# A change to a kernel

A Trainium2 kernel in Tile. Each change is traced through the code before it is run; then its result is given, and at the end why.

## The inputs

From the reference program:

~~~python
D_MODEL = 1024
BATCH = 1
SEQ = 512
DEPTH = 1
GRID_W = 64
CTX_LEN = 256
N_HEADS = 8
HEAD_DIM = 128
D_GDN = N_HEADS * HEAD_DIM
CONV_K = 5
GDN_CHUNK = 64
SGU_GROUPS = 8
SGU_GROUP_DIM = 128
D_SGU = SGU_GROUPS * SGU_GROUP_DIM
SGU_CHUNK = 128
ROWS_PER_CHUNK = SGU_CHUNK // GRID_W
N_EXPERT_GROUPS = 4
EXPERTS_PER_GROUP = 8
N_EXPERTS = N_EXPERT_GROUPS * EXPERTS_PER_GROUP
TOP_K = 2
D_EXPERT = 256
N_MOD = 6
EPS = 1e-6
COL_BETA = 3 * D_GDN
COL_A = COL_BETA + 2 * N_HEADS
COL_Z = COL_A + 2 * N_HEADS
COL_U = COL_Z + D_GDN
COL_V = COL_U + D_SGU
COL_GATE = COL_V + D_SGU
D_IN = COL_GATE + 2 * D_MODEL
kernel_name = 'hybrid_gdn_sgu_hmoe_dit_block'
~~~

The reference program's inputs, by name, type and shape:

~~~text
x: float32 [1, 512, 1024]
c: float32 [1, 1024]
ctx: float32 [1, 256, 1024]
c_ctx: float32 [1024]
ada_w: float32 [1, 1024, 6144]
ada_b: float32 [1, 6144]
norm_mix_g: float32 [1, 1024]
w_in: float32 [1, 1024, 8224]
conv_w: float32 [1, 5, 3072]
a_log: float32 [1, 2, 8]
dt_bias: float32 [1, 2, 8]
gdn_norm_g: float32 [1, 128]
sgu_ln_g: float32 [1, 1024]
sgu_ln_b: float32 [1, 1024]
sgu_w: float32 [1, 8, 128, 128]
sgu_b: float32 [1, 8, 128]
w_branch_a: float32 [1, 1024, 1024]
w_branch_b: float32 [1, 1024, 1024]
w_out: float32 [1, 1024, 1024]
norm_ffn_g: float32 [1, 1024]
router_group_w: float32 [1, 1024, 4]
router_group_b: float32 [1, 4]
router_expert_w: float32 [1, 1024, 32]
router_expert_b: float32 [1, 32]
expert_w1: float32 [1, 32, 1024, 256]
expert_w3: float32 [1, 32, 1024, 256]
expert_w2: float32 [1, 32, 256, 1024]
final_norm_g: float32 [1024]
~~~

## The kernel

This version passes the check below. Parts that the changes do not touch are left out, as marked.

~~~python
from contextlib import ExitStack
import numpy as np
import concourse.bass as bass
import concourse.tile as tile
from concourse import bass_utils, mybir
from concourse import bacc as _bacc
from concourse._compat import with_exitstack
F32 = mybir.dt.float32
F32R = mybir.dt.float32r
I32 = mybir.dt.int32
U32 = mybir.dt.uint32
AF = mybir.ActivationFunctionType
ALU = mybir.AluOpType
PSUM = bass.MemoryType.PSUM
DRAM = bass.MemoryType.DRAM
MUL, ADD, SUB = ALU.mult, ALU.add, ALU.subtract
D = 1024
KT = 8
T = 512
# ... lines 20 to 22 left out
NCC, NLC = 2, 4
NCH = NCC + NLC
NM, NML = 2 * NCH, 2 * NLC
CAP = 128
NS, NB, NW = 5, 15, 5
NR = 32 - NS
# ... lines 29 to 34 stand in the diff
    shape = list(ap.shape)
    idx = [slice(None)] * len(shape)
    idx.insert(axis, None)
    shape.insert(axis, n)
    return ap[tuple(idx)].to_broadcast(shape)
class K:
    def __init__(self, ctx, tc, I, O):
        self.ctx, self.tc, self.nc, self.I, self.O = ctx, tc, tc.nc, I, O
        self.q = 0
        self.chain, self.cpos, self.pace_of = [], 0, 4
    def pool(self, name, bufs=1, space=None, es=None):
        kw = {} if space is None else {"space": space}
        return (es or self.ctx).enter_context(self.tc.tile_pool(name=name, bufs=bufs, **kw))
    def mm3(self, ps, wh, wl, xh, xl, kts=KT, first=True, last=True):
        mm = lambda *a, **k: self.pace(self.nc.tensor.matmul(*a, **k))
        for kt in range(kts):
            mm(ps, wh(kt), xh(kt), start=first and kt == 0, stop=False)
# ... lines 52 to 58 stand in the diff
                               reason="order")
    def pace(self, mm):
        g = int(self.cpos // self.pace_of) - self.LAG
        self.cpos += 1
        if 0 <= g < len(self.chain):
            self.tc.add_manual_dep(mm.ins, self.chain[g].name,
                                   mybir.DependencyInfo(mybir.DependencyClass.NoSync, mybir.DependencyReason.DATA),
                                   reason="scan first")
        return mm
    def consts(self):
        nc, I = self.nc, self.I
        c, k = self.c, self.k
        self.ident = c.tile([128, 128], F32, name="ident")
        nc.gpsimd.memset(self.ident, 0.0)
        nc.gpsimd.affine_select(out=self.ident, in_=self.ident, compare_op=ALU.not_equal, fill=1.0,
# ... lines 74 to 77 left out
        nc.gpsimd.affine_select(out=self.mup, in_=self.ones, compare_op=ALU.is_ge, fill=0.0, base=0,
                                pattern=[[1, 128]], channel_multiplier=-1)
        self.mdn = c.tile([128, 128], F32, name="mdn")
        nc.gpsimd.affine_select(out=self.mdn, in_=self.ones, compare_op=ALU.is_ge, fill=0.0, base=0,
# ... lines 82 to 91 left out
    def split(self, hi, lo, src, lo_eng=None):
        nc = self.nc
        a = nc.scalar.copy(hi, src)
        b = (lo_eng or nc.vector).tensor_tensor(lo, src, hi.bitcast(F32), op=SUB)
# ... lines 96 to 103 left out
    def ada_end(self, r, ps, pool):
        nc = self.nc
        sb = pool.tile([128, 512], F32, tag="stage", bufs=2, name="ada_sb")
        self.ada_op = nc.scalar.copy(sb, ps)
        pt = self.ps.tile([128, 4, 128], F32, tag="wx", bufs=2, name="ada_pt")
        for j in range(4):
            nc.tensor.transpose(pt[:, j, :], sb[:, 128 * j:128 * j + 128], self.ident)
# ... lines 111 to 126 left out
    def rms_rows(self, xt, n, pool, pfx):
        nc = self.nc
        ps = self.ps.tile([128, 512], F32, tag="ms", bufs=2, name=pfx + "ss")
        acc = pool.tile([128, n], F32, name=pfx + "sum")
        for kt in range(KT):
            sq = acc if kt == 0 else pool.tile([128, n], F32, tag=pfx + "sq", bufs=3, name=pfx + "sq")
            nc.scalar.activation(sq, xt[:, kt, :], AF.Square)
            if kt:
                nc.vector.tensor_tensor(acc, acc, sq, op=ADD)
        nc.tensor.matmul(ps[:, :n], self.ones, acc, start=True, stop=True)
        r = pool.tile([128, n], F32, tag=pfx + "rstd", name=pfx + "rstd")
        nc.scalar.activation(r, ps[:, :n], AF.Sqrt, scale=1.0 / D, bias=self.eps[:, 0:1])
        nc.vector.reciprocal(r, r)
        return r
    def modulate(self, kt, xt, sc, sh, hi, lo, n, pool, pfx, dve, lo_eng):
# ... lines 142 to 145 left out
        else:
            nc.scalar.activation(h, xt[:, kt, :], AF.Identity, scale=sc[:, kt:kt + 1], bias=sh[:, kt:kt + 1])
        return self.split(hi[:, kt, :], lo[:, kt, :], h, lo_eng)
    def start(self):
        nc, I, c = self.nc, self.I, self.c
        es = ExitStack()
# ... lines 152 to 160 left out
        ps = self.ps.tile([128, 512], F32, tag="wx", bufs=2, name="ada_ps0")
# ... lines 162 to 170 left out
        for t, r in zip((ct, xt), rs):
# ... lines 172 to 176 left out
        for k in range(2):
            s = c.tile([128, KT], F32, name=f"sc{k}")
            op = nc.vector.scalar_tensor_tensor(s, m[:, k, 8:16], 1.0, self.gmix, op0=ADD, op1=MUL)
            scs.append(s)
        self.first = [(self.ada_op, op)]
        for kt in range(KT):
            self.modulate(kt, ct, scs[1], m[:, 1, 0:8], self.chi, self.clo, TC, sp, "c", True, nc.gpsimd)
            ops = self.modulate(kt, xt, scs[0], m[:, 0, 0:8], self.xhi, self.xlo, T, sp, "x", kt % 4 == 3, nc.vector)
            if kt == 0:
                self.first.append(ops)
        es.close()
    def wtile(self, src, n=128):
# ... lines 189 to 191 left out
        nc.sync.dma_start(raw, src)
        self.q += 1
        ops = self.split(wh, wl, raw, nc.gpsimd if self.q % 3 == 0 else nc.vector)
        if self.q <= 2:
            for op, first in zip(ops, self.first[self.q - 1]):
                self.after(op, first)
        return (lambda kt: wh[:, kt, :]), (lambda kt: wl[:, kt, :])
    def proj_x(self, w, ps, hi=None, lo=None):
# ... lines 200 to 204 left out
    def gates(self):
        nc, c = self.nc, self.c
        es = ExitStack()
# ... lines 208 to 210 left out
        pc = self.psc.tile([128, 256], F32, tag="wc", name="ba_c")
        self.proj_c(w, pc[0:48])
        self.proj_x(w, px[0:48])
        raw = gp.tile([48, TC + T], F32, name="ba_raw")
        nc.scalar.copy(raw[:, :TC], pc[0:48])
        nc.scalar.copy(raw[:, TC:], px[0:48])
        pt = self.ps.tile([128, NCH, 32], F32, tag="ms", bufs=2, name="ba_t")
        for n in range(NCH):
            nc.tensor.matmul(pt[:, n, :], raw[0:32, 128 * n:128 * n + 128], self.ident[0:32, 0:32], start=True, stop=True)
# ... lines 220 to 222 left out
        nc.vector.tensor_tensor(by_n(a), cols(0), bc(self.dtb, 1, NCH), op=ADD)
# ... lines 224 to 231 left out
        nc.scalar.activation(e, ab, AF.Exp, scale=-1.0)
# ... lines 233 to 250 left out
        nc.vector.tensor_tensor(g, sp, bc(na, 2, NCH), op=MUL)
        M = NP * NM
        gg = g.rearrange("p x n h -> p (x n h)")
        pg = self.ps.tile([128, 2, M], F32, tag="ms", bufs=2, name="pg")
        pl = self.ps.tile([128, 2 * M], F32, tag="ms", bufs=2, name="pl")
# ... lines 256 to 267 left out
        dl = gp.tile([128, 2, M], F32, name="dl")
        nc.vector.tensor_tensor(dl, pl.rearrange("p (d m) -> p d m", d=2), Gf, op=SUB)
        self.bdec = tile(c, "bdec")
        nc.scalar.activation(flat(self.bdec), dl, AF.Exp)
# ... lines 272 to 275 left out
        for i, t in enumerate((Gf, flat(eG))):
            pr = self.ps.tile([M, 2, 128], F32, tag="ms", bufs=2, name="pr")
            for k in range(2):
                nc.tensor.transpose(pr[:, k, :], t[:, k], self.ident)
            rs = gp.tile([M, 2, 128], F32, tag="rs", bufs=2, name="rs")
            nc.scalar.copy(rs, pr)
            nc.sync.dma_start(self.rowsd[i].rearrange("k m t -> m k t"), rs)
        es.close()
    def rows(self, i, k, q, m0):
        return bc(self.rowsd[i, k, NM * q + m0:NM * q + NM].rearrange("m t -> (m t)"), 0, 128)
    def conv(self, ps, n, ct, out, eng=None):
# ... lines 287 to 290 left out
        nc.scalar.activation(acc[:, :n], ps[:, :n], AF.Copy, scale=w(2))
# ... lines 292 to 296 left out
    def pair_front(self, q):
        nc, P, O, F = self.nc, self.hq[q % 2], self.hp, self.fp
# ... lines 299 to 302 left out
        gr = F.tile([128, 2, NM, 128], F32, tag="gr", name="gr")
        for d in range(2):
            nc.sync.dma_start(gr[:, d].rearrange("p m t -> p (m t)"), self.rows(0, d, q, 0))
        for d in range(2):
            nc.gpsimd.tensor_tensor(gr[:, d], gr[:, d], bc(self.G[:, d, q], 2, 128), op=SUB)
        E = gr[:, 1]
        nc.vector.tensor_tensor(E, gr[:, 0], gr[:, 1], op=ALU.min)
        nc.scalar.activation(E, E, AF.Exp)
        for kind, base in (("k", 8), ("v", 16), ("q", 0)):
            t = by_head({"k": kT, "q": qT, "v": vt}[kind])
            for h in range(2):
                ct = base + 2 * q + h
                w = self.wtile(self.I["win"][ct])
                if kind != "q":
                    pc = self.psc.tile([128, 256], F32, tag="wc", name="pc")
                    self.proj_c(w, pc)
                px = self.ps.tile([128, 512], F32, tag="wx", bufs=2, name="px")
                self.proj_x(w, px)
                if kind != "q":
                    self.conv(pc, TC, ct, t[:, 0:NCC, h, :])
# ... lines 323 to 326 left out
            if kind == "k":
                X, n1, cf = self.k_side(P, q, kT, gr, E)
            if kind == "v":
                for g in range(0, NM, 4):
                    pt = self.ps.tile([128, 4, 128], F32, tag="ms", bufs=2, name="ptv")
                    for j in range(4):
                        nc.tensor.transpose(pt[:, j, :], vt[:, g + j], self.ident)
                    nc.vector.tensor_tensor(vt[:, g:g + 4], pt, bc(n1[:, g:g + 4], 2, 128), op=MUL)
        Tm = self.inverse(q, gr[:, 0], X)
        ktok = O.tile([128, NM, 128], F32, tag="ktok", name="ktok")
        for g in range(0, NM, 4):
            pt = self.ps.tile([128, 4, 128], F32, tag="ms", bufs=2, name="pt")
            for j in range(4):
                nc.tensor.transpose(pt[:, j, :], kT[:, g + j], self.ident)
            nc.vector.tensor_copy(ktok[:, g:g + 4], pt)
        qd = O.tile([128, 2, NML, 128], F32, tag="qd", name="qd")
# ... lines 343 to 345 left out
        sq = O.tile([128, 2, NML, 128], F32, tag="S", name="sq")
        nc.scalar.activation(sq[:, 0], qT, AF.Square)
        ps = self.ps.tile([128, NML], F32, tag="ms", bufs=2, name="pss")
        for j in range(NML):
            nc.tensor.matmul(ps[:, j:j + 1], sq[:, 0, j, :], self.ones[:, 0:1], start=True, stop=True)
        cq = P.tile([128, NML], F32, tag="cq", name="cq")
        nc.vector.tensor_scalar(cq, ps, EPS, 128.0 * EPS, op0=ADD, op1=MUL)
        S = O.tile([128, 2, NML, 128], F32, tag="S", name="S")
        for g in range(0, NML, 4):
            pq = self.ps.tile([128, 4, 128], F32, tag="ms", bufs=2, name="pq")
# ... lines 356 to 358 left out
        nc.gpsimd.tensor_tensor(S[:, 1], S[:, 0], bc(self.mdn, 1, NML), op=MUL)
        nc.gpsimd.tensor_tensor(S[:, 0], S[:, 0], bc(self.mup, 1, NML), op=MUL)
        return dict(q=q, kT=kT, qd=qd, ktok=ktok, vtok=vt, T=Tm, S=S, cq=cq, cf=cf, st=[None, None])
    def k_side(self, P, q, kT, gr, E):
        nc = self.nc
        ss = P.tile([128, NM], F32, tag="ssk", name="ssk")
        for g in range(0, NM, 4):
            pt = self.ps.tile([128, 4, 128], F32, tag="ms", bufs=2, name="pks")
# ... lines 367 to 371 left out
        nc.scalar.activation(n1, ss, AF.Sqrt, bias=self.eps[:, 0:1])
        nc.vector.tensor_scalar(ss, ss, EPS, None, op0=ADD)
# ... lines 374 to 385 left out
            pk = self.ps.tile([128, 4, 128], F32, tag="ms", bufs=2, name="pk")
# ... lines 387 to 421 left out
    def inverse(self, q, L, td):
        nc = self.nc
        U = self.Tm[q % 2]
# ... lines 425 to 441 left out
        pq = self.ps.tile([128, NM, 32], F32, tag="ms", bufs=2, name="pqt")
# ... lines 443 to 450 left out
        pu = self.ps.tile([128, NM, 32], F32, tag="ms", bufs=2, name="pun")
# ... lines 452 to 457 left out
        put = self.ps.tile([128, NM, 32], F32, tag="ms", bufs=2, name="put")
# ... lines 459 to 472 left out
            pq = self.ps.tile([128, 8, 64], F32, tag="ms", bufs=2, name="pqh")
# ... lines 474 to 480 left out
            pu = self.ps.tile([128, 8, 64], F32, tag="ms", bufs=2, name="puh")
# ... lines 482 to 490 left out
    def scan_step(self, c, step, d):
# ... lines 492 to 498 left out
        ms = [2 * n, 2 * n + 1]
        hops = []
        pc = self.psc.tile([128, 2, 2, 128], F32, tag=f"ch{d}", bufs=1, name="pch")
# ... lines 502 to 515 left out
            i = nc.tensor.matmul(pv[:, h], c["T"][:, d, m, :], R[:, h], start=True, stop=True)
        hops.append(i.ins)
        ns = None
        if not last:
# ... lines 520 to 525 left out
            ns = P.tile([128, 2, 128], F32, tag=f"st{d}", bufs=2, name="ns")
# ... lines 527 to 558 left out
    def pair_out(self, c):
# ... lines 560 to 565 left out
        for g in range(2):
            sq = self.psc.tile([128, 4, 128], F32, tag="po", name="osq")
# ... lines 568 to 573 left out
        nc.gpsimd.tensor_tensor(o, o, bc(r, 2, 128), op=MUL)
# ... lines 575 to 589 left out
    def col_tile(self, tile_i, dst, func, scale=1.0):
# ... lines 591 to 595 left out
        nc.scalar.activation(t, px, func, scale=scale)
# ... lines 597 to 608 left out
    def sgu(self, bp, mp):
        nc, I = self.nc, self.I
# ... lines 611 to 623 left out
        for j in range(8):
# ... lines 625 to 627 left out
            for n in range(4):
                nc.tensor.transpose(pt[:, n, :], t[:, 128 * n:128 * n + 128], self.ident)
            nc.scalar.copy(v[:, j], pt)
            for n in range(4):
                nc.vector.bn_stats(st[:, n, j, :], v[:, j, n, :])
        for g in range(2):
            pr = self.ps.tile([128, 4, 128], F32, tag="ms", bufs=2, name="prs")
# ... lines 635 to 644 left out
        for n in range(4):
            nc.vector.tensor_scalar(v[:, :, n, :], v[:, :, n, :], mv[:, n, 0:1], rs[:, n:n + 1], op0=SUB, op1=MUL)
        for g in range(8):
            next(ada), next(ada)
            u = self.col_tile(TU + g, None, AF.Gelu_apprx_tanh)
            pm = self.ps.tile([128, 4, 128], F32, tag="ms", bufs=2, name="pmx")
# ... lines 651 to 653 left out
            nc.vector.scalar_tensor_tensor(t.rearrange("p (n q) -> p n q", n=4), pm, lng[:, g:g + 1],
                                           bc(t2[:, g, :], 1, 4), op0=MUL, op1=ADD)
# ... lines 656 to 658 left out
    def load_split(self, srcs, pool):
# ... lines 660 to 662 left out
        for k, src in enumerate(srcs):
            y = pool.tile([128, T], F32, tag="yl", bufs=2, name="yl")
            nc.scalar.dma_start(y, src)
            self.split(hi[:, k], lo[:, k], y)
        return hi, lo
    def branch(self, j, gate, wsrc, hi, lo, pool):
        nc = self.nc
        sg = pool.tile([128, 512], F32, tag="gv", bufs=2, name="sg")
        nc.sync.dma_start(sg, self.gd[gate])
# ... lines 672 to 676 left out
    def col_row(self, name, col, pool, rpool=None):
        nc = self.nc
        pt = self.ps.tile([8, 128], F32, tag="ms", bufs=2, name="pcr")
        nc.tensor.transpose(pt, col, self.ident)
        sb = pool.tile([8, 128], F32, tag="crs", bufs=2, name="crs")
        nc.scalar.copy(sb, pt)
        d = self.dp.tile([8, 128], F32, name=name + "d")
        nc.sync.dma_start(d, sb)
        row = (rpool or pool).tile([128, D], F32, name=name)
        nc.sync.dma_start(row, bc(d.rearrange("k p -> (k p)"), 0, 128))
        return row
    def load_wo(self, pool):
        nc = self.nc
        self.wo = []
        for kt in range(KT):
# ... lines 692 to 696 left out
            self.wo.append((wh, wl))
    def tail_rows(self, pool):
        nc, I = self.nc, self.I
# ... lines 700 to 709 left out
        nc.scalar.dma_start(br, bc(I["br"], 0, 128))
        w3 = pool.tile([128, KT, 36], F32, name="w3")
        nc.gpsimd.tensor_tensor(w3, wr, bc(self.mods[1][:, 0, 8:16], 2, 36), op=MUL)
        nc.gpsimd.tensor_tensor(wr, wr, bc(sc, 2, 36), op=MUL)
        pl = self.ps.tile([128, 36], F32, tag="ms", bufs=2, name="plc")
# ... lines 715 to 718 left out
    def tail_mix(self, RM, R3):
        nc, I, c = self.nc, self.I, self.c
        es = ExitStack()
# ... lines 722 to 733 left out
        xs = [load(n) for n in range(3)]
        self.load_parts(self.ER)
        for n in range(4):
            x1 = xs[n] if n < 3 else load(n)
            for h in range(2):
                po = (psq if n % 2 else self.ps).tile([128, 512], F32, tag="wx", bufs=2, name="pwo")
                ts = slice(128 * n, 128 * n + 128)
                cs = slice(512 * h, 512 * h + 512)
# ... lines 742 to 745 left out
            nc.scalar.dma_start(self.x1d[128 * n:128 * n + 128], x1)
            xT = op.tile([128, KT, 128], F32, tag="xT", bufs=1, name="xT")
            for g in range(2):
                pt = self.ps.tile([128, 4, 128], F32, tag="ms", bufs=2, name="pht")
                for j in range(4):
                    k = 4 * g + j
                    nc.tensor.transpose(pt[:, j, :], x1[:, 128 * k:128 * k + 128], self.ident)
                if g:
                    nc.vector.tensor_copy(xT[:, 4 * g:4 * g + 4, :], pt)
                else:
                    nc.scalar.copy(xT[:, 4 * g:4 * g + 4, :], pt)
            pl = self.ps.tile([128, 36], F32, tag="ms", bufs=2, name="plg")
            for kt in range(KT):
                nc.tensor.matmul(pl, xT[:, kt, :], wr[:, kt, :], start=kt == 0, stop=kt == KT - 1)
            ss = op.tile([128, 2], F32, tag="ss2", bufs=2, name="ss2")
            sq = psq.tile([128, D], F32, tag="sq", bufs=1, name="sqx")
            nc.scalar.activation(sq, x1, AF.Square, accum_out=ss[:, 0:1])
            self.norm = nc.scalar.activation(ss[:, 1:2], ss[:, 0:1], AF.Sqrt, scale=1.0 / D, bias=self.eps[:, 0:1])
            nc.vector.reciprocal(ss[:, 1:2], ss[:, 1:2])
            nc.vector.scalar_tensor_tensor(lg[:, n, :], pl, ss[:, 1:2], br, op0=MUL, op1=ADD)
            nc.gpsimd.tensor_tensor(x1, x1, m4, op=MUL)
            nc.vector.scalar_tensor_tensor(x1, x1, ss[:, 1:2], m3, op0=MUL, op1=ADD)
# ... lines 768 to 771 left out
        self.xs = self.pool("xs")
        self.eh = self.pool("eh")
        self.er2 = self.pool("er2")
        self.xst = self.xs.tile([128, KT, 2 * T + 64], F32, name="xst")
        R3.close()
        nc.gpsimd.memset(self.xst[:, :, 2 * T:], 0.0)
        self.load_parts(self.ER + self.ER2 - 4)
        self.route(lg)
    def route_tiles(self):
# ... lines 781 to 793 left out
        self.row = ep.tile([128, 128], F32, name="row")
        self.iot(self.row, [[1, 128]])
    def first_max(self, p, w, tag, out=None):
# ... lines 797 to 799 left out
        nc.vector.tensor_reduce(mx, p, axis=mybir.AxisListType.X, op=ALU.max)
        eq = rp.tile([128, 4, n], F32, name=tag + "e")
        nc.vector.tensor_tensor(eq, p, bc(mx, 2, n), op=ALU.is_equal)
        nc.vector.tensor_tensor(eq, eq, bc(w, 1, 4), op=MUL)
        if out is None:
            out = rp.tile([128, 4], F32, name=tag + "i")
        nc.vector.tensor_reduce(out, eq, axis=mybir.AxisListType.X, op=ALU.max)
        return mx, out, eq
    def route(self, lg):
        nc, c = self.nc, self.c
        es = ExitStack()
        with self.tc.using_default_side("right"):
            rp = self.rp = self.pool("rp", es=es)
        self.psm = self.pool("psm2", space=PSUM)
        X = mybir.AxisListType.X
        BF = mybir.dt.bfloat16
        iot, w8, we, thr, row = self.iot, self.w8, self.we, self.thr, self.row
# ... lines 817 to 819 left out
        nc.vector.tensor_tensor(geq, geq, bc(gi, 2, 4), op=ALU.is_equal)
        t4 = ap.tile([128, 4, 4, 8], F32, name="t4")
        nc.vector.tensor_tensor(t4, le, bc(geq, 3, 8), op=MUL)
        li = ap.tile([128, 4, 8], F32, name="li")
        nc.vector.tensor_reduce(li, t4.rearrange("p n g e -> p n e g"), axis=X, op=ADD)
        ei = ap.tile([128, 2, 4], F32, name="ei")
        l1, i1, eq = self.first_max(li, w8, "a", ei[:, 0])
        nc.vector.tensor_tensor(eq, eq, bc(i1, 2, 8), op=ALU.is_equal)
        nc.vector.scalar_tensor_tensor(li, eq, -3.0e38, li, op0=MUL, op1=ADD)
        l2, _, _ = self.first_max(li, w8, "b", ei[:, 1])
        nc.vector.scalar_tensor_tensor(ei, bc(gi, 1, 2), 8.0, ei, op0=MUL, op1=ADD)
        e8 = ei.rearrange("p k n -> p (k n)")
        OH = ap.tile([128, 8, 32], BF, name="OH")
        nc.vector.tensor_tensor(OH, bc(we, 1, 8), bc(e8, 2, 32), op=ALU.is_equal)
        LT = ap.tile([128, 8, 32], BF, name="LT")
        nc.vector.tensor_tensor(LT, bc(e8, 2, 32), bc(we, 1, 8), op=ALU.is_gt)
        pr = self.ps.tile([128, 4, 32], F32, tag="ms", bufs=2, name="prk")
        for n in range(4):
            ops = [(self.onesb if j < n else self.lt, OH[:, 4 * k + j]) for k in range(2) for j in range(n + 1)]
            ops += [(self.onesb, LT[:, i]) for i in range(8)]
            for i, (a, b) in enumerate(ops):
                nc.tensor.matmul(pr[:, n, :], a, b, start=i == 0, stop=i == len(ops) - 1)
        slot = rp.tile([128, 2, 4, 32], F32, name="slot")
        nc.vector.tensor_tensor(slot, OH.rearrange("p (k n) e -> p k n e", k=2), bc(pr, 1, 2), op=MUL)
        pos = rp.tile([128, 2, 4], F32, name="pos")
        nc.vector.tensor_reduce(pos, slot, axis=X, op=ADD)
        pc = self.ps.tile([128, 2, 32], F32, tag="ms", bufs=2, name="pct")
        for k, t in ((0, LT), (1, OH)):
            for i in range(8):
                nc.tensor.matmul(pc[:, k], self.onesb, t[:, i], start=i == 0, stop=i == 7)
        nc.scalar.copy(self.off, pc[:, 0])
        nc.scalar.copy(self.count, pc[:, 1])
        p8 = pos.rearrange("p k n -> p (k n)")
        ge = rp.tile([128, 8, 9], F32, name="ge")
        nc.vector.tensor_tensor(ge, bc(p8, 2, 9), bc(thr, 1, 8), op=ALU.is_ge)
        r8 = rp.tile([128, 8], F32, name="r8")
        nc.vector.tensor_reduce(r8, ge[:, :, 1:8], axis=X, op=ADD)
        nc.vector.scalar_tensor_tensor(r8, r8, -128.0, p8, op0=MUL, op1=ADD)
        ohr = rp.tile([128, 8, 128], BF, name="ohr")
        for i in range(0, 8, 4):
            nc.vector.tensor_tensor(ohr[:, i:i + 4], bc(row, 1, 4), bc(r8[:, i:i + 4], 2, 128), op=ALU.is_equal)
        ohj = rp.tile([128, 8, 8], F32, name="ohj")
        nc.gpsimd.tensor_tensor(ohj, ge[:, :, 0:8], ge[:, :, 1:9], op=SUB)
        jt = rp.tile([128, 2, 8, 8], BF, name="jt")
        for o in range(2):
            nc.gpsimd.tensor_tensor(jt[:, o], ohj, bc(self.tokn[:, o], 2, 8), op=MUL)
        ptk = self.ps.tile([128, 2, 8], F32, tag="ms", bufs=2, name="ptk")
# ... lines 867 to 869 left out
        nc.vector.tensor_reduce(tkf, ptk.rearrange("p o j -> p j o"), axis=X, op=ADD)
# ... lines 871 to 873 left out
        self.after(nc.vector.tensor_scalar(win, self.off, 2.0 * T - 64, None, op0=ALU.min), self.last)
        nc.vector.tensor_copy(self.offi, win[0:1])
        eg = rp.tile([128, 4, 4], F32, name="eg")
        self.after(nc.vector.tensor_tensor(eg, gl, bc(gm, 2, 4), op=SUB), self.last)
        nc.scalar.activation(eg, eg, AF.Exp)
        pg = rp.tile([128, 4], F32, name="pg_")
        nc.vector.tensor_reduce(pg, eg, axis=X, op=ADD)
        e2 = rp.tile([128, 4], F32, name="e2")
        self.after(nc.vector.tensor_tensor(e2, l2, l1, op=SUB), self.last)
        nc.scalar.activation(e2, e2, AF.Exp)
        nc.vector.scalar_tensor_tensor(pg, e2, 1.0, pg, op0=ADD, op1=MUL)
        nc.vector.reciprocal(self.gate[:, 0, :], pg)
        nc.vector.tensor_tensor(self.gate[:, 1, :], self.gate[:, 0, :], e2, op=MUL)
        kk = rp.tile([128, NR], F32, name="kk")
        self.after(nc.vector.scalar_tensor_tensor(kk, self.count[:, NS:], 32.0, we[:, NS:], op0=MUL, op1=ADD), self.last)
        rel = rp.tile([128, NR, NR], BF, name="rel")
        nc.vector.tensor_tensor(rel, bc(kk, 1, NR), bc(kk, 2, NR), op=ALU.is_gt)
        rank = rp.tile([128, NR], F32, name="rank")
        nc.vector.tensor_reduce(rank, rel, axis=X, op=ADD)
        nc.vector.tensor_tensor(rel[0:1], bc(self.thrr[0:1], 2, NR), bc(rank[0:1], 1, NR), op=ALU.is_equal)
        trr = rp.tile([1, NR, NR], F32, name="trr")
        def by_rank(i, t):
            nc.vector.tensor_tensor(trr, rel[0:1], bc(t, 1, NR), op=MUL)
            by = rp.tile([1, NR], F32, tag="by", name="by")
            nc.vector.tensor_reduce(by, trr, axis=X, op=ADD)
            nc.vector.tensor_copy(self.byi[i], by)
        by_rank(0, self.ids[0:1])
        for j in range(8):
            if j % 2 == 0:
                two = self.eraw_tile("xg", True).rearrange("p (k d) -> p k d", k=2)
            xg = two[:, j % 2]
            gather = nc.gpsimd.indirect_dma_start(out=xg, out_offset=None, in_=self.h2d,
                                                  in_offset=bass.IndirectOffsetOnAxis(ap=tki[:, j:j + 1], axis=0))
            pt = self.psm.tile([128, 8, 128], F32, tag="p2", bufs=2, name="pxt")
            for k in range(KT):
                nc.tensor.transpose(pt[:, k, :], xg[:, 128 * k:128 * k + 128], self.ident)
            nc.scalar.copy(self.xst[:, 0:4, 128 * j:128 * j + 128], pt[:, 0:4])
            nc.vector.tensor_copy(self.xst[:, 4:8, 128 * j:128 * j + 128], pt[:, 4:8])
        end = rp.tile([1, 32], F32, name="end")
        nc.gpsimd.tensor_tensor(end, self.off[0:1], win[0:1], op=SUB)
# ... lines 914 to 923 left out
        nc.vector.tensor_scalar(ce[:, NS:], rank, float(NB), None, op0=ALU.min)
        nc.vector.tensor_tensor(ce[:, NS:], ce[:, NS:], rank, op=ADD)
        nc.vector.tensor_scalar(de[:, NS:], ce[:, NS:], 64.0, float(CAP * NS), op0=MUL, op1=ADD)
        nc.vector.tensor_scalar(ce, de, float(CAP), None, op0=ADD)
        self.after(nc.gpsimd.tensor_tensor(de, de, win, op=SUB), gather)
        dl = rp.tile([128, 2, 8], F32, name="dl")
        for i, t in enumerate((de, ce)):
            nc.gpsimd.tensor_tensor(slot.rearrange("p k n e -> p (k n) e"), OH, bc(t, 1, 8), op=MUL)
            d = nc.vector.tensor_reduce(dl[:, i], slot.rearrange("p k n e -> p (k n) e"), axis=X, op=ADD)
            self.after(d, self.last)
        yrow = rp.tile([128, 8], F32, name="yrow")
        nc.vector.tensor_tensor(yrow, p8, dl[:, 0], op=ADD)
        past = rp.tile([128, 8], F32, name="past")
        nc.vector.tensor_tensor(past, yrow, dl[:, 1], op=ALU.is_ge)
# ... lines 938 to 944 stand in the diff
        BF = mybir.dt.bfloat16
        self.onesb = c.tile([128, 128], BF, name="onesb")
        nc.gpsimd.memset(self.onesb, 1.0)
        self.lt = c.tile([128, 128], BF, name="lt")
        nc.gpsimd.affine_select(out=self.lt, in_=self.onesb, compare_op=ALU.is_gt, fill=0.0, base=0,
                                pattern=[[1, 128]], channel_multiplier=-1)
        self.tokn = c.tile([128, 2, 8], F32, name="tokn")
# ... lines 952 to 957 stand in the diff
        self.cnti = c.tile([1, 32], I32, name="cnti")
        self.mxi = c.tile([1, NS - 1], I32, name="mxi")
        self.byi = [c.tile([1, NR], I32, name=f"byi{i}") for i in range(3)]
        self.posi = c.tile([128, 8], I32, name="posi")
        self.tki = c.tile([128, 8], I32, name="tki")
        self.ysort = self.dp.tile([YROWS + 2 * T, D], F32, name="ysort")
    def define_rows(self):
        nc = self.nc
        v = self.ysort[:BASE].rearrange("(e s r) d -> s r e d", s=4, r=32)
        u = self.ysort[BASE:YROWS].rearrange("(e s r) d -> s r e d", s=2, r=32)
        w = self.ysort[YROWS:].rearrange("(e r) d -> e r d", r=128)
# ... lines 969 to 976 stand in the diff
            second = self.er2 and (i < self.ER + self.ER2 or i % (self.ER + self.ER2) >= self.ER) and i >= self.ER
        if second:
            return self.er2.tile([128, 2048], F32, tag="eraw2", bufs=self.ER2, name=name)
        return self.er.tile([128, 2048], F32, tag="eraw", bufs=self.ER, name=name)
    def units(self):
        big = [(NS + r,) for r in range(NW)]
        small = [(NS + r, NS + r + 1) for r in range(NW, NR, 2)]
        self.U = [(0,)] + [(e, e + 1) for e in range(1, NS, 2)]
        while big or small:
            self.U += big[:1] + small[:2]
            big, small = big[1:], small[2:]
        ins = lambda u: [(e, k) for e in self.U[u] for k in range(2)]
        outs = lambda u: [(e, 2) for e in self.U[u]]
# ... lines 990 to 996 stand in the diff
        while self.loaded < min(n, 96):
            e, k = self.LOADS[self.loaded]
            r = self.eraw_tile("eraw")
            if e < NS:
                nc.sync.dma_start(r, self.I["we"][e, k])
            else:
                if e not in self.eid:
                    self.eid[e] = nc.values_load(self.byi[0][0:1, e - NS:e - NS + 1], engines=(mybir.EngineType.SP,),
                                                 min_val=NS, max_val=31, skip_runtime_bounds_check_because="an expert")
                nc.sync.dma_start(r, self.I["we"][bass.ds(self.eid[e], 1), k].rearrange("o p f -> (o p) f"))
            self.eraw[e, k] = r
            self.loaded += 1
    def window(self, es, past=0):
        nc = self.nc
        n = 128 // len(es)
        xw = self.eh.tile([128, KT, 128], F32, tag="exw", bufs=2, name="exw")
        for i, e in enumerate(es):
            src = self.offi[0:1, e:e + 1] if e < NS else self.byi[1][0:1, e - NS:e - NS + 1]
            o = nc.values_load(src, engines=(mybir.EngineType.DVE,), min_val=0, max_val=2 * T - 64,
                               skip_runtime_bounds_check_because="the windows lie inside the tile")
            nc.vector.tensor_copy(xw[:, :, n * i:n * i + n], self.xst[:, :, bass.ds(o + past, n)])
        return xw
    def unit_in(self, es, w, xw):
        nc, ew = self.nc, self.ew
        n = 128 // len(es)
        p13 = self.ps.tile([128, 512], F32, tag="wx", bufs=2, name="p13")
        for kt in range(KT):
            for i in range(len(es)):
                r = slice(n * i, n * i + n)
                kw = {} if n == 128 else dict(tile_position=(0, n * i))
                nc.tensor.matmul(p13[r], xw[:, kt, r], w[i][kt // 4][:, kt % 4, :], start=kt == 0, stop=kt == KT - 1, **kw)
        hid = ew.tile([128, 256], F32, tag="hid", bufs=1, name="hid")
        nc.scalar.activation(hid, p13[:, 0:256], AF.Silu)
        nc.vector.tensor_tensor(hid, hid, p13[:, 256:512], op=MUL)
        pt = self.ps.tile([128, 2, 128], F32, tag="ms", bufs=2, name="pht2")
        for j in range(2):
            nc.tensor.transpose(pt[:, j, :], hid[:, 128 * j:128 * j + 128], self.ident)
        hT = ew.tile([128, 2, 128], F32, tag="hT", bufs=self.HB, name="hT")
        nc.vector.tensor_copy(hT, pt)
        return hT
    def rows_of(self, e):
# ... lines 1038 to 1044 stand in the diff
        for h in range(2):
            for kt in range(2):
                for i in range(len(es)):
                    r = slice(n * i, n * i + n)
                    kw = {} if n == 128 else dict(tile_position=(0, n * i))
                    nc.tensor.matmul(p2[r, h, :], hT[:, kt, r], w2[i][:, kt, 512 * h:512 * h + 512],
# ... lines 1051 to 1056 stand in the diff
            for a, b in self.PIECES:
                if past <= a < past + n:
                    kw = dict(cond=m > a) if a else {}
                    nc.gpsimd.dma_start(self.ysort[row + a:row + b], y[n * i + a - past:n * i + b - past], **kw)
    def second(self, es, w, w2):
        src = self.mxi[0:1, es[0]:es[0] + 1] if es[0] < NS else self.byi[2][0:1, es[0] - NS:es[0] - NS + 1]
        m = self.nc.values_load(src, min_val=0, max_val=2 * T, skip_runtime_bounds_check_because="an expert has at most T tokens")
        with self.tc.If(m > 64):
# ... lines 1065 to 1087 stand in the diff
        nc.vector.tensor_reduce(mx, self.count[0:1, :], axis=mybir.AxisListType.X, op=ALU.max)
        v = nc.values_load(mx, min_val=0, max_val=T, skip_runtime_bounds_check_because="an expert has at most T tokens")
        with tc.If(v > 128):
            pidx = ew.tile([128, 1], F32, name="pidx")
            nc.gpsimd.iota(pidx, pattern=[[0, 1]], base=0, channel_multiplier=1, allow_small_or_imprecise_dtypes=True)
            dst = ew.tile([128, 3, 32], I32, name="dst")
            tkd = self.dp.tile([2 * T + 3 * 128 + 128, 1], I32, name="tkd")
            zt = ew.tile([128, 4], I32, name="zt")
            nc.vector.memset(zt, 0)
            nc.sync.dma_start(tkd[2 * T:].rearrange("(j p) o -> p (j o)", p=128), zt)
            nc.sync.dma_start(tkd[:2 * T].rearrange("(j p) o -> p (j o)", p=128), self.tki)
            for w in range(3):
                a = ew.tile([128, 32], F32, tag="ova", name="ova")
                nc.vector.tensor_scalar(a, self.count, pidx, -128.0 * (w + 1), op0=SUB, op1=ADD)
                nc.vector.tensor_scalar(a, a, 0.0, 1048576.0, op0=ALU.is_le, op1=MUL)
                nc.vector.tensor_tensor(a, a, self.off, op=ADD)
                nc.vector.tensor_scalar(a, a, pidx, 128.0 * (w + 1) + YROWS, op0=ADD, op1=ADD)
                nc.vector.tensor_copy(dst[:, w, :], a)
            cnt = ew.tile([1, 32], I32, name="cnt")
            nc.vector.tensor_copy(cnt, self.count[0:1, :])
            with tc.For_i(0, 32, 1) as e:
                v = nc.values_load(cnt[0:1, bass.ds(e, 1)], min_val=0, max_val=T,
                                   skip_runtime_bounds_check_because="an expert has at most T tokens")
                for w in range(3):
                    with tc.If(v > 128 * (w + 1)):
                        self.expert_dyn(e, w, dst, tkd)
    def expert_dyn(self, e, w, dst, tkd):
        nc, ew = self.nc, self.ew
        ET = mybir.EngineType
        o = nc.values_load(self.offi[0:1, bass.ds(e, 1)], engines=(ET.SP,), min_val=0, max_val=2 * T,
                           skip_runtime_bounds_check_because="a count of the 2 T assignments")
        di = ew.tile([128, 1], I32, tag="di", name="di")
        nc.vector.tensor_copy(di, dst[:, w, bass.ds(e, 1)])
        si = ew.tile([128, 1], I32, tag="dsi", name="dsi")
# ... lines 1122 to 1134 stand in the diff
            nc.tensor.transpose(pt, xg[:, 128 * k:128 * k + 128], self.ident)
            nc.vector.tensor_copy(xT[:, k, :], pt)
        p13 = self.ps.tile([128, 512], F32, tag="wx", bufs=2, name="dp13")
        for k in range(KT):
            nc.tensor.matmul(p13, xT[:, k, :], raw[k // 4][:, 512 * (k % 4):512 * (k % 4) + 512],
                             start=k == 0, stop=k == KT - 1)
        hid = ew.tile([128, 256], F32, tag="hid", bufs=1, name="dhid")
        nc.scalar.activation(hid, p13[:, 0:256], AF.Silu)
        nc.vector.tensor_tensor(hid, hid, p13[:, 256:512], op=MUL)
        for k in range(2):
            pt = self.ps.tile([128, 128], F32, tag="ms", bufs=2, name="dpt2")
            nc.tensor.transpose(pt, hid[:, 128 * k:128 * k + 128], self.ident)
            nc.vector.tensor_copy(hT[:, k, :], pt)
        y = ew.tile([128, D], F32, tag="ey", bufs=self.EY, name="dy")
        for h in range(2):
            p2 = self.ps.tile([128, 512], F32, tag="wx", bufs=2, name="dp2")
            for k in range(2):
                nc.tensor.matmul(p2, hT[:, k, :], raw[2][:, 1024 * k + 512 * h:1024 * k + 512 * h + 512],
                                 start=k == 0, stop=k == 1)
            nc.vector.tensor_tensor(y[:, 512 * h:512 * h + 512], p2, self.m5[:, 512 * h:512 * h + 512], op=MUL)
        nc.gpsimd.indirect_dma_start(out=self.ysort, out_offset=bass.IndirectOffsetOnAxis(ap=di, axis=0),
                                     in_=y, in_offset=None, bounds_check=YROWS + 2 * T - 1, oob_is_err=False)
    def combine_load(self):
        nc, I = self.nc, self.I
# ... lines 1159 to 1195 stand in the diff
        self.c = self.pool("const")
        self.ps = self.pool("psm", space=PSUM)
        L0, L1, L2, L3, L5, R1, R3 = (ExitStack() for _ in range(7))
        right = lambda: tc.using_default_side("right")
        self.wp = self.pool("wp", es=L1)
        self.hx = self.pool("hx", es=L0)
        self.k = self.pool("first", es=L5)
# ... lines 1203 to 1239 left out
        es = ExitStack()
# ... lines 1241 to 1270 left out
        self.x1d = self.dp.tile([T, D], F32, name="x1d")
        self.er = self.pool("er")
        self.eraw, self.parts, self.hids, self.loaded = {}, {}, {}, 0
        self.nraw, self.er2, self.eid = 0, None, {}
        self.units()
# ... lines 1276 to 1284 stand in the diff
         expert_w1, expert_w3, expert_w2, final_norm_g):
    A = lambda t: np.ascontiguousarray(np.asarray(t))
    cm = lambda t: A(np.asarray(t).T.reshape(KT, 128, -1).transpose(1, 0, 2))
    col = lambda v: A(np.asarray(v).reshape(-1, 128).T)
    tiles = lambda w: A(np.asarray(w).reshape(KT, 128, -1, 128).transpose(2, 1, 0, 3))
    w = np.asarray(w_in)[0]
    I = {}
# ... lines 1292 to 1321 left out
    I["fg"] = A(final_norm_g)
    w13 = np.concatenate([np.asarray(expert_w1)[0], np.asarray(expert_w3)[0]], 2)
    w13 = w13.reshape(32, 2, 4, 128, 512).transpose(0, 1, 3, 2, 4).reshape(32, 2, 128, 2048)
    w2 = np.asarray(expert_w2)[0].reshape(32, 2, 128, D).transpose(0, 2, 1, 3).reshape(32, 1, 128, 2048)
    I["we"] = np.concatenate([w13, w2], 1)
    return I
@with_exitstack
def tile_block(ctx: ExitStack, tc: tile.TileContext, I, O):
    K(ctx, tc, I, O).run()
# ... lines 1331 to 1333 left out
    I = {k: nc.dram_tensor(k, v.shape, F32, kind="ExternalInput").ap() for k, v in arrays.items()}
# ... lines 1335 to 1339 left out
~~~

## The check

Each version is built for the chip and then run in the instruction-level simulator with its race detector on. The run must end, and the outputs must be finite and agree with the reference within bounds. A version can fail by a data race, a semaphore race, a deadlock, NaN or inf, wrong values, a read of memory that it has not written, or a refusal by the build. The simulator fills memory that was never written with NaN and refuses most reads of bytes that still belong to an earlier tile. Tile gives a tile its slot at its first write; tiles of one tag take their slots in the order in which the code first writes them, while other ready work may be reordered; a deadlock over slots is found when the kernel is built.

## Change 1, to the kernel above

~~~diff
--- before.py
+++ after.py
@@ -29,6 +29,7 @@
 NL = NR - NB
 BASE = CAP * (NS + NB)
 YROWS = BASE + 64 * NL
+LAST = YROWS - 128
 EPS = 1e-6
 TZ, TU, TV, TG = 24, 32, 40, 48
 def bc(ap, axis, n):
@@ -52,7 +53,7 @@
             mm(ps, wh(kt), xl(kt), start=False, stop=False)
             mm(ps, wl(kt), xh(kt), start=False, stop=last and kt == kts - 1)
     ER, ER2, EY, HB = 8, 8, 4, 2
-    PIECES, XL = ((0, 32), (32, 48), (48, 64), (64, 96), (96, 128)), (3,)
+    PIECES = ((0, 32), (32, 48), (48, 64), (64, 96), (96, 128))
     PACE, LAG, LEAD = (4, 4, 4, 4), 2, (180, 120, 60, 60)
     def after(self, op, first):
         self.tc.add_manual_dep(op.ins, first.ins.name, mybir.DependencyInfo(mybir.DependencyClass.NoSync, mybir.DependencyReason.DATA),
@@ -938,7 +939,14 @@
         nc.vector.tensor_scalar(dl[:, 0], dl[:, 0], -1.0, float(YROWS), op0=MUL, op1=ADD)
         nc.vector.tensor_tensor(past, past, dl[:, 0], op=MUL)
         nc.vector.tensor_tensor(yrow, yrow, past, op=ADD)
+        nc.vector.tensor_scalar(self.rel, yrow, float(-LAST), None, op0=ADD)
+        nc.vector.tensor_scalar(past, yrow, float(LAST), None, op0=ALU.is_ge)
+        nc.vector.tensor_scalar(dl[:, 0], yrow, float(YROWS), None, op0=ALU.is_ge)
+        nc.vector.tensor_tensor(dl[:, 0], dl[:, 0], past, op=SUB)
+        nc.vector.tensor_scalar(dl[:, 0], dl[:, 0], 1.0, None, op0=ADD)
+        nc.vector.tensor_tensor(yrow, yrow, dl[:, 0], op=MUL)
         nc.vector.tensor_copy(self.posi, yrow)
+        nc.vector.tensor_tensor(self.gate2, self.gate.rearrange("p k n -> p (k n)"), dl[:, 0], op=MUL)
         es.close()
     def moe_setup(self):
         nc, c = self.nc, self.c
@@ -952,6 +960,8 @@
         for o, (pat, m) in enumerate((([[0, 8]], 1), ([[0, 2], [128, 4]], 0))):
             nc.gpsimd.iota(self.tokn[:, o], pattern=pat, base=0, channel_multiplier=m, allow_small_or_imprecise_dtypes=True)
         self.gate = c.tile([128, 2, 4], F32, name="gate")
+        self.gate2 = c.tile([128, 8], F32, name="gate2")
+        self.rel = c.tile([128, 8], F32, name="rel")
         self.count = c.tile([128, 32], F32, name="count")
         self.off = c.tile([128, 32], F32, name="off")
         self.offi = c.tile([1, 32], I32, name="offi")
@@ -969,8 +979,8 @@
         src = self.I["wo"][0:128]
         src4 = src.rearrange("(r e) d -> r e d", e=4)
         return [lambda b=b, e=e: nc.sync.dma_start(v[b, :, e:min(e + 4, NS + NB)], src4[:, :min(4, NS + NB - e)]) for b in range(1, 4) for e in range(0, NS + NB, 4)] + \
-            [lambda e=e: nc.sync.dma_start(u[1, :, e:min(e + 4, NL)], src4[:, :min(4, NL - e)]) for e in range(0, NL, 4)] + \
-            [lambda e=e: nc.sync.dma_start(w[e], src) for e in range(2 * T // 128)]
+            [lambda e=e: nc.sync.dma_start(u[1, :, e:min(e + 4, NL - 2)], src4[:, :min(4, NL - 2 - e)]) for e in range(0, NL - 2, 4)] + \
+            [lambda e=e: nc.sync.dma_start(w[e], src) for e in range(2 * T // 128)] + [lambda: nc.sync.dma_start(self.ysort[LAST:YROWS], src)]
     def eraw_tile(self, name, second=None):
         if second is None:
             i, self.nraw = self.nraw, self.nraw + 1
@@ -990,7 +1000,8 @@
         self.LOADS = ins(0)
         for u in range(1, len(self.U)):
             self.LOADS += ins(u) + outs(u - 1)
-        self.LOADS += outs(len(self.U) - 1)
+        n = len(self.U) - 1
+        self.LOADS = [p for p in self.LOADS if p[0] not in self.U[n] + self.U[n - 1] or p in ins(n - 1)] + outs(n - 1) + ins(n) + outs(n)
         self.LOADS.sort(key=lambda p: p[0] >= NS)
     def load_parts(self, n):
         nc = self.nc
@@ -1038,7 +1049,7 @@
         return self.nc.values_load(self.cnti[0:1, e:e + 1] if e < NS else self.byi[2][0:1, e - NS:e - NS + 1],
                                    engines=(mybir.EngineType.Pool,), min_val=0, max_val=2 * T,
                                    skip_runtime_bounds_check_because="an expert has at most T tokens")
-    def unit_out(self, es, w2, hT, past=0):
+    def unit_out(self, es, w2, hT, past=0, write=True):
         nc, ew = self.nc, self.ew
         n = 128 // len(es)
         p2 = self.psm.tile([128, 2, 512], F32, tag="p2", bufs=2, name="p2")
@@ -1051,6 +1062,8 @@
                                      start=kt == 0, stop=kt == 1, **kw)
         y = ew.tile([128, D], F32, tag="ey", bufs=self.EY, name="ey")
         nc.vector.tensor_tensor(y, p2.rearrange("p a b -> p (a b)"), self.m5, op=MUL)
+        if not write:
+            return y
         for i, e in enumerate(es):
             m = self.rows_of(e)
             row = CAP * e if e < NS + NB else BASE + 64 * (e - NS - NB)
@@ -1065,23 +1078,32 @@
             self.unit_out(es, w2, self.unit_in(es, w, self.window(es, 64)), 64)
     def experts(self):
         done, cur, xw = 0, None, self.xst[:, :, 0:128]
-        for u in range(len(self.U) + 1):
+        second = lambda e, k: self.eraw.pop((e, k)).rearrange("p (k c) -> p k c", k=2)
+        first = lambda es: [[self.eraw.pop((e, k)).rearrange("p (k c) -> p k c", k=4) for k in range(2)] for e in es]
+        for u in range(len(self.U)):
             self.load_parts(done + self.ER + self.ER2)
             last, cur = cur, None
-            if u < len(self.U):
+            if u < len(self.U) - 1:
                 es = self.U[u]
-                w = [[self.eraw.pop((e, k)).rearrange("p (k c) -> p k c", k=4) for k in range(2)] for e in es]
+                w = first(es)
                 cur = es, w, self.unit_in(es, w, xw)
-                if u + 1 < len(self.U):
-                    xw = self.window(self.U[u + 1])
+                xw = self.window(self.U[u + 1])
                 done += 2 if len(es) == 1 else 0
             if last:
                 es, w, hT = last
-                w2 = [self.eraw.pop((e, 2)).rearrange("p (k c) -> p k c", k=2) for e in es]
+                w2 = [second(e, 2) for e in es]
                 self.unit_out(es, w2, hT)
                 done += 1 if len(es) == 1 else 6
                 if len(es) == 2 and es[0] < NS + NB:
                     self.second(es, w, w2)
+        self.load_parts(96)
+        self.combine_load()
+        self.overflow()
+        self.combine_first()
+        es = self.U[-1]
+        hT = self.unit_in(es, first(es), xw)
+        self.combine_rows()
+        self.combine_last(self.unit_out(es, [second(e, 2) for e in es], hT, write=False))
     def overflow(self):
         nc, tc, ew = self.nc, self.tc, self.ew
         mx = ew.tile([1, 1], I32, name="mx")
@@ -1122,13 +1144,13 @@
         nc.sync.dma_start(si, tkd[bass.ds(o + 128 * (w + 1), 128), :])
         raw = []
         for k in range(3):
-            r = self.eraw_tile("draw")
+            r = self.eraw_tile("draw", False)
             nc.sync.dma_start(r, self.I["we"][bass.ds(e, 1), k].rearrange("o p f -> (o p) f"))
             raw.append(r)
         xg = ew.tile([128, D], F32, tag="ey", bufs=self.EY, name="dxg")
         nc.gpsimd.indirect_dma_start(out=xg, out_offset=None, in_=self.h2d,
                                      in_offset=bass.IndirectOffsetOnAxis(ap=si, axis=0))
-        buf = self.eraw_tile("dbuf").rearrange("p (k t) -> p k t", t=128)
+        buf = self.eraw_tile("dbuf", False).rearrange("p (k t) -> p k t", t=128)
         xT, hT = buf[:, 0:KT], buf[:, KT:KT + 2]
         for k in range(KT):
             pt = self.ps.tile([128, 128], F32, tag="ms", bufs=2, name="dpt")
@@ -1159,37 +1181,48 @@
         row = self.xst.rearrange("p k t -> p (k t)")
         self.xs4 = [row[:, D * n:D * n + D] for n in range(4)]
         self.gr = row[:, 4 * D:5 * D]
-        self.res_load([n for n in range(5) if n not in self.XL])
-    def res_load(self, ns, first=None):
-        for n in ns:
-            i = self.nc.sync.dma_start(*((self.xs4[n], self.x1d[128 * n:128 * n + 128]) if n < 4 else (self.gr, bc(self.I["fg"], 0, 128))))
-            if first:
-                self.after(i, first)
-    def combine(self):
+        for n in range(4):
+            nc.sync.dma_start(self.xs4[n], self.x1d[128 * n:128 * n + 128])
+        nc.sync.dma_start(self.gr, bc(I["fg"], 0, 128))
+    def combine_first(self):
+        nc = self.nc
+        self.yk = []
+        for n in range(4):
+            y = self.eraw_tile("yk", False).rearrange("p (k d) -> p k d", k=2)
+            for k in range(2):
+                nc.gpsimd.indirect_dma_start(out=y[:, k, :], out_offset=None, in_=self.ysort,
+                                             in_offset=bass.IndirectOffsetOnAxis(ap=self.posi[:, 4 * k + n:4 * k + n + 1], axis=0))
+            self.yk.append(y)
+        wt = self.eraw_tile("wt", False).rearrange("p (i t) -> p i t", t=128)
+        pw = self.ps.tile([128, 4, 128], F32, tag="ms", bufs=2, name="pwt")
+        for n in range(4):
+            for k in range(2):
+                i = 4 * k + n
+                nc.vector.tensor_scalar(wt[:, i], self.row, self.rel[:, i:i + 1], self.gate[:, k, n:n + 1], op0=ALU.is_equal, op1=MUL)
+            nc.vector.tensor_tensor(wt[:, n], wt[:, n], wt[:, 4 + n], op=ADD)
+            nc.tensor.transpose(pw[:, n, :], wt[:, n], self.ident)
+        self.wt = wt[:, 8:12]
+        nc.scalar.copy(self.wt, pw)
+    def combine_rows(self):
+        nc = self.nc
+        for n, (y, x) in enumerate(zip(self.yk, self.xs4)):
+            a = y[:, 0, :]
+            nc.vector.scalar_tensor_tensor(a, a, self.gate2[:, n:n + 1], x, op0=MUL, op1=ADD)
+            nc.vector.scalar_tensor_tensor(a, y[:, 1, :], self.gate2[:, 4 + n:5 + n], a, op0=MUL, op1=ADD)
+    def combine_last(self, yl):
         nc, ew = self.nc, self.ew
-        gr, xs = self.gr, self.xs4
-        for n in range(4):
-            y = self.eraw_tile("yk").rearrange("p (k d) -> p k d", k=2)
-            for k in range(2):
-                g = nc.gpsimd.indirect_dma_start(out=y[:, k, :], out_offset=None, in_=self.ysort,
-                                                 in_offset=bass.IndirectOffsetOnAxis(ap=self.posi[:, 4 * k + n:4 * k + n + 1], axis=0))
-                if n == 0 and k == 0:
-                    self.res_load(self.XL, g)
-            a, x = y[:, 0, :], xs[n]
-            nc.vector.scalar_tensor_tensor(a, a, self.gate[:, 0, n:n + 1], x, op0=MUL, op1=ADD)
-            nc.vector.scalar_tensor_tensor(a, y[:, 1, :], self.gate[:, 1, n:n + 1], a, op0=MUL, op1=ADD)
+        for n, (y, x) in enumerate(zip(self.yk, self.xs4)):
+            a, sq = y[:, 0, :], y[:, 1, :]
+            pc = self.psm.tile([128, 2, 512], F32, tag="p2", bufs=2, name="pcl")
+            for h in range(2):
+                nc.tensor.matmul(pc[:, h, :], self.wt[:, n], yl[:, 512 * h:512 * h + 512], start=True, stop=True)
+            nc.vector.tensor_tensor(a, a, pc.rearrange("p a b -> p (a b)"), op=ADD)
             ss = ew.tile([128, 2], F32, tag="fss", bufs=2, name="fss")
-            nc.scalar.activation(y[:, 1, :], a, AF.Square, accum_out=ss[:, 0:1])
+            nc.scalar.activation(sq, a, AF.Square, accum_out=ss[:, 0:1])
             nc.scalar.activation(ss[:, 1:2], ss[:, 0:1], AF.Sqrt, scale=1.0 / D, bias=self.eps[:, 0:1])
-            (nc.gpsimd if n < 3 else nc.vector).tensor_tensor(x, a, gr, op=MUL)
             nc.vector.reciprocal(ss[:, 1:2], ss[:, 1:2])
-            for h in range(2):
-                hs = slice(512 * h, 512 * h + 512)
-                if h:
-                    nc.vector.tensor_scalar(a[:, hs], x[:, hs], ss[:, 1:2], None, op0=MUL)
-                else:
-                    nc.scalar.activation(a[:, hs], x[:, hs], AF.Copy, scale=ss[:, 1:2])
-            nc.sync.dma_start(self.O["out"][128 * n:128 * n + 128], a)
+            nc.vector.scalar_tensor_tensor(x, a, ss[:, 1:2], self.gr, op0=MUL, op1=MUL)
+            nc.sync.dma_start(self.O["out"][128 * n:128 * n + 128], x)
     def run(self):
         nc, tc = self.nc, self.tc
         self.dp = self.pool("dram", space=DRAM)
@@ -1276,9 +1309,6 @@
         self.tail_mix(RM, R3)
         self.ew = self.pool("ew")
         self.experts()
-        self.combine_load()
-        self.overflow()
-        self.combine()
 def pack(x, c, ctx, c_ctx, ada_w, ada_b, norm_mix_g, w_in, conv_w, a_log, dt_bias, gdn_norm_g,
          sgu_ln_g, sgu_ln_b, sgu_w, sgu_b, w_branch_a, w_branch_b, w_out, norm_ffn_g,
          router_group_w, router_group_b, router_expert_w, router_expert_b,
~~~

### Trace

1. Hunks in diff order.
- New constant `LAST = YROWS - 128`.
- `XL` is dropped.
- The end of `route` computes `self.rel`, a masked `yrow`, and `self.gate2`.
- `moe_setup` adds two [128, 8] F32 tiles in `c`.
- `define_rows` fills ten 64-row blocks instead of twelve, plus `ysort[LAST:YROWS]`.
- `units` reorders the tail of `LOADS`.
- `unit_out` gets `write=False`, which returns `y`.
- `experts` takes the last unit out of the loop, with `combine_load` and `overflow` before it.
- `expert_dyn` puts its `draw` and `dbuf` tiles in tag `eraw`.
- `combine` becomes `combine_first`, `combine_rows` and `combine_last`, which use `er`, `ms` and `p2`.
- `run` loses three calls.

2. Constants. NR = 27 and NL = 12. BASE = 128*20 = 2560, YROWS = 2560 + 768 = 3328, LAST = 3200. In `units`, `big` has 5 singles and `small` has 11 pairs, (10,11) to (30,31). `U` holds 3 + 5 + 11 = 19 units. The loop takes one big and two small five times, and a last trip takes (30,31). So `U[18]` = (30,31), whose rows start at 2560 + 64*10 = 3200. That equals LAST, and the pair fills exactly 128 rows.

3. Masking. `dl[:, 0]` = (yrow >= 3328) - (yrow >= 3200) + 1. For yrow 100 it is 1, for 3250 it is 0, for 3400 it is 1. `self.rel` is taken before the masking: 50 for yrow 3250, negative below LAST, and at least 128 for overflow rows. `posi` becomes 0 for tokens of the last unit, and `gate2` becomes 0 there. `self.gate` is written earlier in `route`, in (k n) order, and `posi`, `rel` and `gate2` all use index 4*k+n. `dl` and `past` have no further old reader after these lines. The arithmetic closes.

4. Does a masked gather of row 0 read unwritten bytes or NaN, which 0 would not cancel? Row 0 belongs to unit 0. In `unit_out`, piece (0, 32) has `kw = dict(cond=m > a) if a else {}`, so with a = 0 it is written unconditionally. Finite.

5. Fill coverage. For `u`, e = 0, 4, 8; the last is `u[1, :, 8:10]` from `src4[:, :2]`, so shapes match. Rows 3200 to 3327 come from `src`, [128, D], the same shape as the slice. The list grows from 26 to 27 entries. Its consumer is among lines left out, so whether it takes a fixed number is not visible. No live `posi` names those rows in any case.

6. `LOADS`. The filter drops everything of experts 28 to 31 except ins(17), then appends outs(17), ins(18), outs(18). Total stays 96. From the end: 94-95 outs(18), 90-93 ins(18), 88-89 outs(17), 86-87 outs(16), 82-85 ins(17), 81 outs(15), 77-80 ins(16). Are the tiles loaded before they are popped? At the start of u = 17, `done` = 78 (units 0 to 15), so 94 are loaded. Unit 17 needs 82-85 and unit 16 needs 86-87: present. At u = 18, `done` = 84, and `min(100, 96)` loads the rest; 88-89 are present. `load_parts(96)` finds nothing left to load.

7. Slot cycle? Loads alternate eight in `er` and eight in `er2`. Index 93 displaces 77 in `er2`, read by `unit_in` of unit 16 in trip u = 16, before the load of trip 17. Indices 94 and 95 displace 78 and 79, also read by then. None of these three loads waits on a later reader.

8. Are the last unit's weights overwritten by the overflow or the combine? i = 88 to 95 satisfy `i % 16 >= 8`, so all live weights (90 to 95) are in `er2`. `draw`, `dbuf`, `yk` and `wt` pass `False` and go to `er`. There 80 to 87 are outs(15), ins(16), ins(17) and outs(16) pieces, all consumed by trip 18. `yk` takes four and `wt` one of eight slots. In the overflow body three traces of four tiles share eight slots, so the third reuses the first's. Those tiles have their last reader inside their own trace, and nothing holds them later. No cycle.

9. `xst`. `combine_load` overwrites columns 0 to 5119 of its flat row while unit 18 is still to run. Does `unit_in` read `xst` afterwards? At u = 17, `xw = self.window(self.U[u + 1])` copies unit 18's window into `exw`. The last `unit_in` reads `xw`. The copy precedes the DMA in the code, and Tile orders the write after that tracked read. Trip 18 calls no `second`, as es[0] = 28 is not below 20, so no further window is taken. Closed.

10. Position of the selected rows. The window start is `min(off, 2T-64)`, and `de` subtracts `win`, so `yrow` already counts rows from the clipped start. Expert 30 fills rows 0-63 of `y` and expert 31 fills 64-127, matching rel 0-63 and 64-127. Could a rank of 15 or more exceed 64 tokens? Sixteen such experts would need 16*65 = 1040 assignments against 1024. No.

11. `combine_first` operands. `wt` viewed `(i t)` has 16 blocks; 0-7 are masks, 8-11 the transposed result. `tensor_scalar` takes `self.row`, [128, 128], with two F32 [P, 1] scalars, which the Trainium skill's VectorE page allows since both have one dtype. `self.row` is made in `route_tiles` from `ep`; the lines that open that pool are left out. `route` reads it after `R3.close()`, so it likely does not belong to R3, and no printed later line closes it. Among the operands of `combine_first` this remains the one unseen lifetime.

12. The product. The mask is [token, slot]; after transposing, `self.wt[:, n]` is [slot, token]. The Trainium skill's TensorE page gives `lhsT.T @ rhs`, so `pc` is [token, 512], with selected rows times `gate`. Unselected rows of `yl` are finite: windows hold tokens or the zeroed tail of `xst`. Each half is 512 fp32, one bank, with `start=True`.

13. PSUM and tag order. `pwt` takes one `ms` bank before `pht2`; it depends on `wt`, whose first write follows the `yk` gathers. The gathers depend on earlier `ysort` writes and on `overflow`, never on unit 18. `pcl` uses tag `p2` after the last `p2`, which the vector multiply frees. Four `pcl` tiles over two slots each end at the vector add. VectorE reads one PSUM input per instruction. No cycle.

14. The rest. `combine_rows` uses `gate2` and `xs4`; `sq` reuses `y[:, 1, :]` after its last read; `x` is overwritten by the final product after `combine_rows` read it, and then stored. `ss` order is Square, Sqrt, reciprocal, product: out = a * rstd * gr, as before. The `ey` tile `yl` comes after the overflow's tiles in order. `XL` and `res_load` have no printed user left. SBUF growth is 64 bytes per partition of payload.

15. Weighing. No fault follows from the printed lines. The riskiest new access is the live `er2` weights held across `overflow` and the combine; `self.eraw_tile("draw", False)` and its siblings close it. The unseen lifetime of `self.row` and the unseen consumer of the fill list keep some doubt. The forecast is that the version passes.

Verdict before the run: it passes the check (chance of passing: 83 in 100).

### Result

The version passed the check.

## Why change 1 passed

A near version deadlocked:

~~~text
DeadlockException: Deadlock detected!
Tile draw_9950 (needed by I-9748, BassTileConditionalBlock from kernel.py::1112) is waiting for a slot of tag 'eraw2' of pool 'er2' (bufs=8); only 6 of that tag's slots are held (by eraw_9587, eraw_9592, eraw_9594, eraw_9648, eraw_9707, eraw_9709), but this control-flow block can't start until as many are free as its body uses.
If the tiles on a line above must be live at the same time, raise bufs= for their tag or give some of them another tag.
  line 1366, in kernel: with tile.TileContext(nc, schedule_with_timeline_sim=True) as tc:
~~~

From that version to this one:

~~~diff
--- before.py
+++ after.py
@@ -981,5 +981,5 @@
         return [lambda b=b, e=e: nc.sync.dma_start(v[b, :, e:min(e + 4, NS + NB)], src4[:, :min(4, NS + NB - e)]) for b in range(1, 4) for e in range(0, NS + NB, 4)] + \
             [lambda e=e: nc.sync.dma_start(u[1, :, e:min(e + 4, NL - 2)], src4[:, :min(4, NL - 2 - e)]) for e in range(0, NL - 2, 4)] + \
-            [lambda e=e: nc.sync.dma_start(w[e], src) for e in range(2 * T // 128)]
+            [lambda e=e: nc.sync.dma_start(w[e], src) for e in range(2 * T // 128)] + [lambda: nc.sync.dma_start(self.ysort[LAST:YROWS], src)]
     def eraw_tile(self, name, second=None):
         if second is None:
@@ -1145,5 +1145,5 @@
         raw = []
         for k in range(3):
-            r = self.eraw_tile("draw")
+            r = self.eraw_tile("draw", False)
             nc.sync.dma_start(r, self.I["we"][bass.ds(e, 1), k].rearrange("o p f -> (o p) f"))
             raw.append(r)
@@ -1151,5 +1151,5 @@
         nc.gpsimd.indirect_dma_start(out=xg, out_offset=None, in_=self.h2d,
                                      in_offset=bass.IndirectOffsetOnAxis(ap=si, axis=0))
-        buf = self.eraw_tile("dbuf").rearrange("p (k t) -> p k t", t=128)
+        buf = self.eraw_tile("dbuf", False).rearrange("p (k t) -> p k t", t=128)
         xT, hT = buf[:, 0:KT], buf[:, KT:KT + 2]
         for k in range(KT):
@@ -1189,10 +1189,10 @@
         self.yk = []
         for n in range(4):
-            y = self.eraw_tile("yk").rearrange("p (k d) -> p k d", k=2)
+            y = self.eraw_tile("yk", False).rearrange("p (k d) -> p k d", k=2)
             for k in range(2):
                 nc.gpsimd.indirect_dma_start(out=y[:, k, :], out_offset=None, in_=self.ysort,
                                              in_offset=bass.IndirectOffsetOnAxis(ap=self.posi[:, 4 * k + n:4 * k + n + 1], axis=0))
             self.yk.append(y)
-        wt = self.eraw_tile("wt").rearrange("p (i t) -> p i t", t=128)
+        wt = self.eraw_tile("wt", False).rearrange("p (i t) -> p i t", t=128)
         pw = self.ps.tile([128, 4, 128], F32, tag="ms", bufs=2, name="pwt")
         for n in range(4):
~~~

The danger is slot space while unit 18 waits. `experts` holds its weights across `overflow()` and `combine_first()`, then pops them. By `LOADS` they are parts 90 to 95, six tiles. Each index modulo 16 lies between 10 and 15, so `eraw_tile` puts all six in `er2`, leaving two of its eight slots free.

`self.eraw_tile("draw", False)` and the same argument on `dbuf` keep every overflow tile in `er`, whose parts 80 to 87 are read by then.

The near version let the running count decide. With 96 parts loaded, the twelve overflow tiles take 96 to 107. The first eight fall in `er`; 104 to 107, the third `expert_dyn`, fall in `er2`. Four are needed and two are free. The message says this: tag 'eraw2', bufs=8, 6 held, and the block cannot start until as many are free as its body uses. The six holders are likely parts 90 to 95. Their readers come after the block; `p13` shares tag `wx` with the block's `dp13`, so they cannot free slots first.

The rule comes from the message. By the same count the four `yk` tiles, 108 to 111, would also meet `er2`; that is not run.

On a chip. No chip run of this version is shown, and a pass in the simulator leaves that open.

The trace in hindsight. The forecast was right. Step 8 decided it: live weights 90 to 95 in `er2`, new tiles in `er`. It asked about overwriting; the near run shows that the harm is a wait for slots, and the same lines close that.

Step 1 is false in "fills ten 64-row blocks": `u[1, ...]` with r=32 fills only the upper 32 rows of each of ten blocks. The other numbers recount: 19 units, 96 loads, 26 to 27 fills, done = 78 and 84, 1040 against 1024.

Steps 5 and 11 rested on left-out lines, the consumer of the fill list and the pool of `self.row`. The pass settles both for the checker.

To carry over. When tiles are held live across a conditional block in Tile, count per tag the slots that they hold and the slots that the block's body uses, working out each tile's pool from the running index where a helper chooses it.
